# A change to a kernel

A Trainium2 kernel in raw Bass. Each change is traced through the code before it is run; then its result is given, and at the end why.

## The inputs

From the reference program:

~~~python
D_MODEL = 1024
BATCH = 1
SEQ = 512
DEPTH = 1
RMS_EPS = 1e-6
NEG_INF = -1e30
S5_WIDTH = D_MODEL // 2
S5_GROUP = 16
S5_GROUPS = S5_WIDTH // S5_GROUP
S5_STATE = 64
N_Q_HEADS = 16
N_KV_HEADS = 4
HEAD_DIM = 64
Q_PER_KV = N_Q_HEADS // N_KV_HEADS
WINDOW = 128
ATTN_BLOCK = 128
N_BUCKETS = 32
MAX_DISTANCE = 128
PEER_HEADS = 8
PEER_KEY_DIM = 128
N_SUB_KEYS = 128
N_EXPERTS = N_SUB_KEYS * N_SUB_KEYS
PEER_TOPK = 16
PEER_TOKEN_BLOCK = 128
Q_WIDTH = N_Q_HEADS * HEAD_DIM
KV_WIDTH = N_KV_HEADS * HEAD_DIM
GATE_WIDTH = 2 * D_MODEL
IN_WIDTH = S5_WIDTH + Q_WIDTH + 2 * KV_WIDTH + GATE_WIDTH
DEPTH_2 = 2
A_HEADS = 4
A_QK_DIM = 64
A_V_DIM = 2 * A_QK_DIM
B_Q_HEADS = 8
B_KV_HEADS = 2
B_HEAD_DIM = 64
BAND_BLOCK = 128
C_HEADS = 4
C_Q_RANK = 384
C_KV_RANK = 256
C_NOPE_DIM = 128
C_ROPE_DIM = 64
C_V_DIM = 128
ROPE_THETA = 10000.0
Q_BLOCK = 128
MIX_WIDTH = 512
N_BRANCH = 3
D_FF = 2816
EPS = 1e-6
NEG_INF_2 = -1e30
A_QK_COLS = A_HEADS * 2 * A_QK_DIM
def setup_inputs(seed=0):
    out = dict(first_inputs(seed))
    for name, value in second_inputs(seed + 1).items():
        if name != "x":
            out[name + "_2"] = value
    return out
def setup_inputs(seed=0):
    import zlib
    import numpy as np
    out = dict(_drawn_inputs(seed))
    spreads = {}
    factors = {'ln1_g': 7.16,
     'b_gate': 8.0,
     's5_lambda_re': 8.0,
     's5_log_step': 2.674,
     's5_b_re': 3.605,
     's5_b_im': 3.636,
     's5_c_re': 3.603,
     's5_c_im': 3.57,
     'q_norm_g': 8.0,
     'k_norm_g': 8.0,
     'rel_bias_table': 5.329,
     'attn_sinks': 8.0,
     'ln2_g': 8.0,
     'peer_w_query': 2.982,
     'peer_sub_keys': 2.987,
     'peer_u': 3.305,
     'peer_v': 2.954,
     'b_gate_2': 8.0,
     'b_sinks_2': 25.291,
     'c_q_norm_2': 8.0,
     'c_kv_norm_2': 8.0,
     'a_subln_2': 4.993,
     'ffn2_norm_2': 4.389}
    for name, (base, spread) in spreads.items():
        noise = np.random.default_rng([zlib.crc32(name.encode()), seed]).standard_normal(out[name].shape)
        drawn = base * np.exp(spread * noise) if base else spread * noise
        out[name] = __import__('jax').numpy.asarray(drawn.astype(out[name].dtype))
    for name, factor in factors.items():
        out[name] = (out[name] * factor).astype(out[name].dtype)
    return out
~~~

## The kernel

This version passes the check below. Parts that the changes do not touch are left out, as marked.

~~~python
from contextlib import ExitStack
import numpy as np
import concourse.bass as bass
from concourse import mybir
F32 = mybir.dt.float32
F32R = mybir.dt.float32r
U32 = mybir.dt.uint32
ALU = mybir.AluOpType
ACT = mybir.ActivationFunctionType
AX = mybir.AxisListType
P = 128
T = 512
D = 1024
KD = D // P
# ... lines 15 to 18 left out
S5_TILES = 16
S5_CH = 4
S5_GROUPS = 2 * S5_TILES
LAG = 8
STEPS = T // LAG
HEADS1, KV1 = 16, 4
PEER_H, TOPK, SUBK = 8, 16, 128
PICKS = PEER_H * TOPK
FF = 22
# ... lines 28 to 31 left out
WINDOW = 2 * TOPK
# ... lines 33 to 38 left out
STAGES_1 = {
    "u": whole(4, 8), "q": whole(8, 8), "k": whole(2, 8), "v": whole(2, 8), "gate_s": whole(6, 8) + [[(0, 4), (4, 8)]] * 2, "glu": whole(8, 4),
# ... lines 41 to 45 left out
    "in_a": whole(12, 8), "gate_a": whole(8, 8), "in_b0": whole(4, 8), "br_a": whole(8, 4),
    "in_b": whole(2, 8), "gate_b": whole(8, 8), "br_b": whole(8, 4),
    "in_c": [[(0, 4), (4, 8)]] * 2 + whole(4, 8), "uq": whole(8, 3), "ukv": whole(4, 2), "uv": [[(0, 8)], [], [], []], "gate_c": whole(8, 8), "br_c": whole(8, 4),
    "out": whole(8, 8), "up2": FFN_UP, "down2": FFN_DOWN,
}
# ... lines 51 to 57 stand in the diff
        self.first = []
        self.loads = []
        for j, parts in enumerate(chunks):
            if j % share:
                self.first.append(self.first[-1])
                continue
            self.first.append(len(self.loads))
            self.loads += [(k0, k0 + share * (k1 - k0)) for k0, k1 in parts]
        self.tiles = len(self.loads)
    def block(self, j):
        return j % self.share * (self.chunks[j][0][1] if self.share > 1 else 0)
# ... lines 69 to 76 left out
AT_1, TILES_1, CHUNKS_1 = places(STAGES_1, 0)
# ... lines 78 to 88 left out
        self.sem, self.before, self.per = sem, before, per
    def at(self, n, l, extra=0):
        if l is None:
            return n + extra
        if l is END:
            return self.before + DEPTH * self.per + n + extra
        return l * self.per + (self.before + n) + extra
# ... lines 96 to 99 left out
def build(nc, d):
    ctx = ExitStack()
    with ctx:
        base = (nc.sbuf_base + 511) // 512 * 512
        top = [base]
        def at(name, shape, dt, offset):
            return nc.alloc_sbuf_tensor_at(name, shape, dt, offset=offset)
# ... lines 107 to 117 left out
        work = sb("work", [P, 4, T])
# ... lines 119 to 178 left out
        place = lambda n: mark + 4 * T * n
# ... lines 180 to 182 left out
        u_step = at("u_step", [P, S5_GROUPS, STEPS], F32, place(4))
        y_step = at("y_step", [P, S5_GROUPS, STEPS], F32, place(4))
        brow = work[0:HEADS1, 3, 0:3 * P]
        tabs = at("tabs", [32, HEADS1 + 3 * P], F32, place(9))
        nmask = at("nmask", [HEADS1, 3 * P], F32, place(10))
        c_im = at("c_im", [P, S5_TILES, 32], F32, place(11))
        bin_ = at("bin", [P, 2, S5_TILES, 16], F32, place(12))
        btmp = at("btmp", [P, S5_TILES, 16], F32, place(13))
        grow_a = at("grow_a", [P, S5_TILES, 4 * 16], F32, place(12))
        grow_b = at("grow_b", [P, S5_TILES, 4 * 16], F32, place(14))
        to_state = at("to_state", [P, 2, S5_TILES, P], F32, place(8))
        s5_scan = at("s5_scan", [P, 2, S5_TILES, STEPS], F32, place(8))
        s5_h = at("s5_h", [P, 2, S5_TILES, STEPS], F32, place(12))
# ... lines 196 to 202 stand in the diff
        assert place(33) <= limit
        c_neg = rstd[:].rearrange("p (t c) -> p t c", c=32)
        d_col = at("d_col", [P, S5_GROUPS], F32, late + 2048)
        powers = at("powers", [P, 2, 3, S5_TILES], F32, late + 2048 + 4 * S5_GROUPS)
        a = Area(mark)
        sgh = a("sgh", [P, S5_CH, T], F32R)
        sgl = a("sgl", [P, S5_CH, T], F32R)
        gate1 = a("gate1", [P, KD, T])
        gate_s = at("gate_s", [P, KD, T], F32, base)
        start_c = at("start_c", [P, S5_TILES, STEPS], F32, base + 4 * 4 * T)
        start_s = at("start_s", [P, S5_TILES, STEPS], F32, base + 4 * 6 * T)
# ... lines 214 to 256 left out
        row_tiles = {**{f"{c}{b}": t[:, b, :] for c, t in (("o", rows_o), ("x", rows_x), ("w", rows_w)) for b in range(4)},
                     "work": flat_row(work), "raw": flat_row(raw)}
        RING_ROWS = ["o0", "o1", "o2", "o3", "work", "w1", "w3", "w0", "w2", "x0", "x1", "x2", "x3"]
        FIRST_ROWS = RING_ROWS[:5] + ["raw", "w1", "w3", "x0", "x2", "w0", "w2", "x1", "x3"]
        row_of = FIRST_ROWS + [RING_ROWS[n % len(RING_ROWS)] for n in range(NB * PICKS - len(FIRST_ROWS))]
        row_use = [row_of[:n + 1].count(r) for n, r in enumerate(row_of)]
        row_last = [max([m for m in range(n) if row_of[m] == r], default=None) for n, r in enumerate(row_of)]
        RAW_FREE = 1 + row_of.index("raw")
        ROWS_W_FREE = 1 + max(n for n, r in enumerate(row_of) if r[0] == "w" and r != "work")
        psum = ctx.enter_context(nc.psum_tensor("bank", [P, 8 * T], F32))
        bank = [psum[:, i * T:(i + 1) * T] for i in range(8)]
# ... lines 268 to 273 stand in the diff
            return ctx.enter_context(nc.semaphore(name))
        w_loaded = [sem(f"w_loaded{i}") for i in range(RAWS)]
        w_hi = sig("w_hi", 0, 2 * FFN_HI + sum(AT_L[s].tiles for s in HI_STAGES))
        w_split = sig("w_split", TILES_1, TILES_L)
        product = sig("product", TILES_1, done_in_layer(TILES_L))
# ... lines 279 to 322 left out
        s5_zero = sem("s5_zero")
        s5_neg = sem("s5_neg")
# ... lines 325 to 328 left out
        s5_copied = sem("s5_copied")
        s5_lags = sem("s5_lags")
        s5_lag_read = sem("s5_lag_read")
        s5_lagged = sem("s5_lagged")
        s5_in = sem("s5_in")
        s5_in_read = sem("s5_in_read")
        s5_state = sem("s5_state")
        s5_c_powers = sem("s5_c_powers")
        s5_out = sem("s5_out")
        s5_gelu = sem("s5_gelu")
        s5_y_out = sem("s5_y_out")
        s5_y_in = [sem(f"s5_y_in{j}") for j in range(S5_CH)]
# ... lines 341 to 386 left out
        def item_1(i):
            pair, rest = divmod(i, 4)
            g, m = divmod(rest, 2)
            return 2 * pair + m, g
        def item_b(i):
            pair, rest = divmod(i, 2 * NB)
# ... lines 393 to 415 left out
        def _(sp):
            sp.dma_start(c1[:], d["cols1"]).then_inc(c1_loaded, 16)
            for n in range(2):
                half = slice(n * KD // 2, (n + 1) * KD // 2)
                sp.dma_start(x[:, half, :], d["xT"].rearrange("(k p) t -> p k t", p=P)[:, half, :]).then_inc(x_loaded[n], 16)
# ... lines 421 to 440 left out
            sp.dma_start(c_re[:], d["s5_c"][:, 0:S5_TILES * 32].rearrange("p (t c) -> p t c", c=32)).then_inc(loaded, 16)
            sp.dma_start(c_im[:], d["s5_c"][:, S5_TILES * 32:].rearrange("p (t c) -> p t c", c=32)).then_inc(loaded, 16)
# ... lines 443 to 448 left out
            sp.wait_ge(*read_at(AT_1["br_s"], 7, None))
# ... lines 450 to 455 left out
            with sp.Fori(0, DEPTH) as l:
                def base_row(name, r):
                    return l * (total_rows[name] * P) + r * P
                def stage_l(stage, source):
                    a_ = AT_L[stage]
# ... lines 461 to 465 left out
                def ffn(up, down):
                    a_, r = AT_L[up], per["w8_l"]
# ... lines 468 to 473 left out
                    a_, r = AT_L[down], per["w2_l"]
# ... lines 475 to 496 left out
                sp.dma_start(d["out"][k * P:(k + 1) * P, :], xn_out[:, k, :]).then_inc(stored, 16)
            sp.wait_ge(stored, 16 * KD)
        @block.gpsimd
        def _(gp):
            gp.memset(ones[:], 1.0).then_inc(made, 1)
# ... lines 502 to 508 stand in the diff
                for c0 in range(0, w, step):
                    c = slice(c0, min(c0 + step, w))
                    last = gp.tensor_tensor(wl[:, slot, c], raw[:, rslot, c], f32(wh[:, slot, c]), ALU.subtract)
                return last
            def split(n, l, nblk, extra=0, turns=0, behind_fetch=0):
# ... lines 514 to 516 left out
                if l is not None or n >= RING:
                    gp.wait_ge(product.sem, product.at(done(n + 1 - RING, l), l, extra))
# ... lines 519 to 521 left out
                gp.wait_ge(w_loaded[rslot], landed if l is None else l * (16 * TILES_L // RAWS) + landed + turns)
# ... lines 523 to 525 left out
                if behind_fetch:
                    high.then_inc(high_written.sem, 1)
                    gp.wait_ge(high_written.sem, high_written.at(behind_fetch, l))
                else:
                    gp.drain()
                low_half(slot, rslot, w).then_inc(w_split.sem, 1)
            def stage(at_, l):
                for n, (k0, k1) in enumerate(at_.loads):
                    split(at_.tile0 + n, l, k1 - k0)
            def fetch(n):
                if n == 0 or n == TOPK:
                    gp.wait_ge(p_pick, n // TOPK + 1)
                elif n % WINDOW == 0:
                    gp.wait_ge(p_pick, n // WINDOW + 2)
                if row_of[n] == "raw":
                    gp.wait_ge(w_split.sem, w_split.at(TILES_1, None))
                if row_last[n] is not None:
                    gp.wait_ge(p_mixed, row_last[n] + 1)
                elif row_of[n] == "x0":
                    gp.wait_ge(x_half_read, 1)
                elif row_of[n] in ("w1", "w3"):
                    gp.wait_ge(product.sem, product.at(TILES_1 - 2, None))
                elif row_of[n] == "w0":
                    gp.wait_ge(product.sem, product.at(TILES_1, None))
# ... lines 550 to 563 left out
            gp.wait_ge(p_mixed, ROWS_W_FREE)
            with gp.Fori(0, DEPTH) as l:
                def rest(tile, hi, nblk, extra=0):
                    slot, rslot = (TILES_1 + tile) % RING, (TILES_1 + tile) % RAWS
                    w = nblk * P
                    gp.wait_ge(w_hi.sem, w_hi.at(hi + 1, l, extra))
                    low_half(slot, rslot, w).then_inc(w_split.sem, 1)
                def ffn(up, down, hi):
                    a_ = AT_L[up]
# ... lines 573 to 592 left out
        def _(pe):
            def linear(at_, j, l, operand, ready=None, extra=(0, 0), share=(0, 1)):
                b, k_use = chunk_bank(at_, j)
                if share[0] == 0 and (l is not None or k_use > 0):
                    pe.wait_ge(acc_read[b].sem, acc_read[b].at(k_use, l, extra[1]))
                last = at_.chunks[j][-1][1] - 1
                for n, (k0, k1) in enumerate(at_.chunks[j]):
                    tile = at_.tile0 + at_.first[j] + n
                    slot = (tile if l is None else TILES_1 + tile) % RING
                    if share[0] == 0:
                        pe.wait_ge(w_split.sem, w_split.at(tile + 1, l, extra[0]))
                    step = (k1 - k0) // share[1] if share[1] > 1 else k1 - k0
                    for k in range(k0 + share[0] * step, k0 + (share[0] + 1) * step):
                        if ready and j == 0:
                            signal, first = ready
                            pe.wait_ge(signal.sem, signal.at(first + k + 1, l))
                        c = slice((at_.block(j) + k - k0) * P, (at_.block(j) + k - k0 + 1) * P)
                        ah, al = operand(k)
                        pe.matmul(bank[b][:], wh[:, slot, c], ah, start=k == 0, stop=False)
                        pe.matmul(bank[b][:], wh[:, slot, c], al, start=False, stop=False)
                        mm = pe.matmul(bank[b][:], wl[:, slot, c], ah, start=False, stop=k == last)
                    if share[0] == share[1] - 1:
                        mm.then_inc(product.sem, 1)
            def first_two(at_, l, ready):
# ... lines 617 to 621 left out
                for k in range(KD):
                    pe.wait_ge(ready[0].sem, ready[0].at(ready[1] + k + 1, l))
# ... lines 624 to 632 left out
            def normed(k):
# ... lines 634 to 636 left out
            def pair(h, lo):
                return lambda k: (h[:, k, :], lo[:, k, :])
# ... lines 639 to 656 left out
            def sum_squares(l):
# ... lines 658 to 660 left out
                pe.matmul(total[:], ones[:], square_sum, start=True, stop=True).then_inc(summed.sem, 1)
# ... lines 662 to 680 left out
            def value_linear(at_, j0, l, operand):
                part = at_.chunks[j0:j0 + NB]
# ... lines 683 to 714 left out
            ready = normed_ready()
            first_two(AT_1["u"], None, ready)
            for j in range(2, 4):
                linear(AT_1["u"], j, None, normed)
            pe.wait_ge(loaded, LOADS)
            wait_turn(None)
# ... lines 721 to 786 stand in the diff
                pe.wait_ge(qk_square, j + 1)
                if j < 8:
                    for qb in range(NB):
                        c = HEADS1 * qb + 2 * j
                        mm = pe.matmul(score[0][:, c:c + 2], qk_work[j % 2][:, qb * P:(qb + 1) * P], halves[:, 0:P:64], start=True, stop=True)
                else:
                    if j > 8:
# ... lines 794 to 803 stand in the diff
                linear(AT_1["br_s"], j, None, pair(sgh, sgl), ready)
                if j < 2:
                    head_sums(8 + j)
            pe.wait_ge(qk_done, 2)
            pe.wait_ge(bias_in, 16)
            s0, pairs = 0, HEADS1 * NB // 2
            def turn_1(i):
                pe.wait_ge(prob_ready.sem, prob_ready.at(i + 1, None))
                wait_turn(None)
                for b in range(1 - item_1(i)[1], NB):
                    mm = pe.transpose(turn[:, b * P:(b + 1) * P], p_tile_1(i)[:, b * P:(b + 1) * P], ident[:])
# ... lines 815 to 857 left out
            ready = operand_ready(8)
            for j in range(8):
                linear(AT_1["out"], j, None, pair(mixh1, mixl1), ready)
            ready = normed_ready()
# ... lines 862 to 931 left out
            for q in range(WINDOWS):
                tc, part = divmod(q, 4)
# ... lines 934 to 950 left out
            with pe.Fori(0, DEPTH) as l:
                use = Counter(**ONE_AHEAD)
                def ffn(up, down):
                    ready = normed_ready()
# ... lines 955 to 963 left out
                    ready = operand_ready(FF)
# ... lines 965 to 967 left out
                ready = normed_ready()
# ... lines 969 to 1000 left out
                pe.wait_ge(turn_read.sem, turn_read.at(use["turn"], l))
                pe.wait_ge(total_read.sem, total_read.at(use["total"], l))
# ... lines 1003 to 1060 left out
                pe.wait_ge(total_read.sem, total_read.at(use["total"], l))
# ... lines 1062 to 1066 left out
                for j in range(8):
                    linear(AT_L["uq"], j, l, pair(chh, chl), (xn_ready, a0))
                    if j == 0:
                        pe.wait_ge(turn_read.sem, turn_read.at(use["turn"], l))
# ... lines 1071 to 1106 left out
                ready = operand_ready(8)
# ... lines 1108 to 1113 left out
        def _(act):
# ... lines 1115 to 1119 left out
            def norm(n, l, source, ready, width, hi, beside):
                for k in range(n):
# ... lines 1122 to 1125 left out
                    act.activation(work[:, use["sqbuf"] % 2, :], source(k), ACT.Square).then_inc(sq_ready.sem, 1)
# ... lines 1127 to 1132 left out
                act.wait_ge(summed.sem, summed.at(use.next("total"), l))
                inverse_root(rstd[:], total[:], width).then_inc(total_read.sem, 1)
# ... lines 1135 to 1138 left out
            def high_and_square(k, l, gain, ready, warmed=True):
                act.wait_ge(*ready)
# ... lines 1141 to 1144 left out
                act.activation(work[:, k % 2, :], x[:, k, :], ACT.Square).then_inc(sq_ready.sem, 1)
# ... lines 1146 to 1150 left out
            def root(l):
                act.wait_ge(summed.sem, summed.at(use.next("total"), l))
                inverse_root(rstd[:], total[:], D).then_inc(total_read.sem, 1)
            def token_root(l):
                act.wait_ge(turned.sem, turned.at(use.next("turn"), l))
                inverse_root(v_scale, turn[:, 0:NB], D).then_inc(turn_read.sem, 1)
# ... lines 1157 to 1184 left out
            def copy_turn(dst, l, src=None):
                act.wait_ge(turned.sem, turned.at(use.next("turn"), l))
                act.activation(dst, turn[:] if src is None else src, ACT.Copy).then_inc(turn_read.sem, 1)
# ... lines 1188 to 1209 left out
            steps_y = d["y_scratch"].rearrange("(g c) (a n) -> a c g n", c=16, a=LAG)
            for j in range(S5_CH):
                act.wait_ge(*whole_at(AT_1["u"], j, None))
# ... lines 1213 to 1215 left out
                act.wait_ge(*read_at(AT_1["u"], j, None))
# ... lines 1217 to 1219 left out
            act.activation(c_neg, c_im[:], ACT.Copy, scale=-1.0).then_inc(s5_neg, 1)
            def read_beside(i):
                stage, jj = BESIDE_S5[i]
                if stage == "gate_s":
                    gate(AT_1["gate_s"], jj, None, gate_s[:, jj, :], cs[:, jj:jj + 1])
                    return
                dst = {"q": q1[:, jj, :], "k": q1[:, (8 + jj) % 10, :], "v": work[:, 2 + jj % 2, :]}[stage]
                b, _k = chunk_bank(AT_1[stage], jj)
                act.wait_ge(*whole_at(AT_1[stage], jj, None))
                act.activation(dst, bank[b][:], ACT.Copy).then_inc(acc_read[b].sem, 1)
# ... lines 1230 to 1236 stand in the diff
                for a_ in range(LAG):
                    act.dma_start(u_step[16 * a_:16 * a_ + 16, :, :], steps_u[a_]).then_inc(s5_u_in, 16)
            def shift_lags():
# ... lines 1240 to 1265 stand in the diff
                    act.wait_ge(brow_ready, 1)
# ... lines 1267 to 1283 stand in the diff
                act.wait_ge(*read_at(AT_1["q" if j < 8 else "k"], j if j < 8 else j - 8, None))
                if j >= 2:
                    act.wait_ge(qk_sum, j - 1)
                act.activation(qk_work[j % 2], q1[:, j, :], ACT.Square).then_inc(qk_square, 1)
            def query_root():
                act.wait_ge(qk_sum, 8)
                act.activation(q_rms[:], score[0][:, 0:HEADS1 * NB], ACT.Sqrt, bias=eps[:], scale=1.0 / 64).then_inc(qk_root, 1)
            def key_root(j):
                act.wait_ge(qk_sum, j + 1)
                act.activation(qk_work[2 + j % 2], score[(j + 1) % 2][:], ACT.Sqrt, bias=eps[:], scale=1.0 / 64).then_inc(qk_root, 1)
            for j in range(2):
                head_squares(j)
            for j in range(4):
                act.wait_ge(*whole_at(AT_1["glu"], 2 * j + 1, None))
# ... lines 1298 to 1300 left out
                act.activation(work[:, j % 2, :], bank[b][:], ACT.Tanh, scale=0.5).then_inc(acc_read[b].sem, 1)
# ... lines 1302 to 1309 left out
            act.wait_ge(*whole_at(AT_1["br_s"], 7, None))
            pairs = HEADS1 * NB // 2
            for j in range(pairs + 5):
# ... lines 1313 to 1326 left out
                if j >= 5 and j % 4 == 1:
                    m = (j - 5) // 4
                    if m == 0:
                        act.wait_ge(*read_at(AT_1["br_s"], 7, None))
# ... lines 1331 to 1336 left out
            act.wait_ge(summed.sem, summed.at(use.next("total"), None))
            act.activation(token_rms[:], total[:, 0:NB], ACT.Sqrt, bias=eps[:], scale=1.0 / D).then_inc(total_read.sem, 1)
            for j in range(8):
                b, _k = chunk_bank(AT_1["query"], j)
                act.wait_ge(*whole_at(AT_1["query"], j, None))
                act.activation(qp[:, j, :], bank[b][:], ACT.Copy).then_inc(acc_read[b].sem, 1)
            def gate_exp(q):
                act.wait_ge(p_best, q + 2)
                cols = slice(q * WINDOW, (q + 1) * WINDOW)
                act.activation(pgate[:, cols], pgate[:, cols], ACT.Exp).then_inc(p_exp, 1)
# ... lines 1347 to 1391 left out
            with act.Fori(0, DEPTH) as l:
# ... lines 1393 to 1407 left out
                def ffn(up, down, following):
# ... lines 1409 to 1411 left out
                    with act.Fori(0, 11) as i:
                        for p in range(2):
                            ba, ka = chunk_bank(at_, 2 * p)
                            act.wait_ge(acc_read[ba].sem, acc_read[ba].at(ka + 1, l, i))
                            act.activation(work[:, p, :], work[:, p, :], ACT.Silu).then_inc(silu_ready.sem, 1)
# ... lines 1417 to 1446 left out
                batch(BATCH_A, BANKS_A, l, lambda k: oraw[:, k, :], lambda k: (total_read.sem, total_read.at(use["total"] - 3 + k, l)),
# ... lines 1448 to 1527 left out
        def _(dve):
# ... lines 1529 to 1538 left out
            def norm(n, l, src, gain, emit):
                first = use["xn"]
                use.next("xn", n)
                for k in range(n + 1):
                    if k < n:
                        if k == 0:
                            dve.wait_ge(total_read.sem, total_read.at(use.next("total"), l))
# ... lines 1546 to 1569 left out
            def low_and_add(k, l, gain):
# ... lines 1571 to 1573 left out
                if k > 0:
                    dve.wait_ge(sq_ready.sem, sq_ready.at(n, l))
                    dve.tensor_tensor(square_sum, work[:, 0, :] if k == 1 else square_sum, work[:, k % 2, :], ALU.add).then_inc(sq_added.sem, 1)
# ... lines 1577 to 1595 left out
            def normalise(t, l, slot, w, sink):
                dve.wait_ge(exp_ready.sem, exp_ready.at(t + 1, l))
                s_, r_ = stat[:, 8 + slot:9 + slot], stat[:, 24 + slot:25 + slot]
# ... lines 1599 to 1605 left out
                dve.tensor_scalar(work[:, slot, 0:w], work[:, slot, 0:w], r_, None, ALU.mult).then_inc(prob_ready.sem, 1)
# ... lines 1607 to 1693 left out
            dve.wait_ge(turned.sem, turned.at(use.next("turn"), None))
            dve.tensor_tensor(brow, turn[0:HEADS1, 0:3 * P], nmask[:], ALU.add).then_inc(turn_read.sem, 1)
# ... lines 1696 to 1700 left out
            for k in range(8):
                c_, s_ = turns[:, 0, k, :], turns[:, 1, k, :]
# ... lines 1703 to 1731 left out
            dve.tensor_copy(s5_decay[:], kk.unsqueeze(2).to_broadcast([P, S5_TILES, STEPS]))
            settle()
            dve.memset(s5_decay[:, :, 0:1], 0.0)
            diagonal = work[96:P, 0, :].rearrange("p (g c) -> p g c", c=16)
            grid = [32, S5_GROUPS, 16]
            dve.tensor_tensor(diagonal, d_col[96:P, :].unsqueeze(2).to_broadcast(grid),
# ... lines 1738 to 1744 stand in the diff
            settle()
            dve.memset(stat[:, 62:63], 0.0).then_inc(s5_lag_read, 1)
            flat = lambda t_: t_.rearrange("p t n -> p (t n)")
# ... lines 1748 to 1758 stand in the diff
                settle()
            for ri in range(2):
                dve.tensor_tensor_scan(flat(s5_scan[:, ri, :, :]), flat(s5_decay[:]), flat(s5_z[:, ri, :, :]), 0.0, ALU.mult, ALU.add)
            for ri in range(2):
                dve.memset(s5_h[:, ri, :, 0:1], 0.0)
            settle()
            c_, s_ = start_c[:, :, 0:STEPS - 1], start_s[:, :, 0:STEPS - 1]
            z2, z3 = (s5_scan[:, ri, :, 0:STEPS - 1] for ri in range(2))
            h_re, h_im = (s5_h[:, ri, :, 1:STEPS] for ri in range(2))
            t0, t1 = (s5_z[:, ri, :, 0:STEPS - 1] for ri in range(2))
            dve.tensor_tensor(h_re, c_, z2, ALU.mult)
# ... lines 1770 to 1778 left out
            for half in range(2):
                r, ch = slice(64 * half, 64 * half + 64), slice(16 * half, 16 * half + 16)
                p_, q_ = (powers[r, ri, 0, :].unsqueeze(2).to_broadcast([64, S5_TILES, 16]) for ri in range(2))
                ta, tb = (t_[r, :, 0:16] for t_ in temps)
                d0, d1 = (c_pow[r, ri, :, 0, :] for ri in range(2))
                dve.tensor_tensor(d0, c_re[r, :, ch], p_, ALU.mult)
                dve.tensor_tensor(ta, c_neg[r, :, ch], q_, ALU.mult)
                dve.tensor_tensor(d1, c_neg[r, :, ch], p_, ALU.mult)
                dve.tensor_tensor(tb, c_re[r, :, ch], q_, ALU.mult)
                settle()
                dve.tensor_tensor(d0, d0, ta, ALU.add)
                dve.tensor_tensor(d1, d1, tb, ALU.subtract)
            settle()
# ... lines 1792 to 1797 stand in the diff
                settle()
            def key_norm(j):
                root = qk_work[2 + j % 2]
                dve.wait_ge(qk_root, j - 8 + 2)
                dve.reciprocal(root, root)
                settle()
                dve.scalar_tensor_tensor(q1[:, j, :], q1[:, j, :], cs[:, 32:33], root, ALU.mult, ALU.mult).then_inc(qk_done, 1)
            for j in range(4):
                dve.wait_ge(*read_at(AT_1["glu"], 2 * j + 1, None))
                t_ = work[:, 2 + j % 2, :]
# ... lines 1808 to 1819 left out
            for j in range(8):
                dve.wait_ge(*read_at(AT_1["gate_s"], j, None))
# ... lines 1822 to 1831 left out
            for t in range(pairs // 2 + 3):
# ... lines 1833 to 1857 left out
                if t >= 4 and t % 2 == 0:
                    dve.wait_ge(summed.sem, summed.at(use.next("total"), None))
                    split(total[:], q1h[:, (t - 4) // 2, :], attended_low((t - 4) // 2)).then_inc(total_read.sem, 1)
# ... lines 1861 to 1874 left out
            for j in range(8):
                dve.wait_ge(*read_at(AT_1["gate_a"], j, None))
# ... lines 1877 to 1887 left out
            dve.wait_ge(total_read.sem, total_read.at(use.next("total"), None))
# ... lines 1889 to 1931 left out
            def pick_experts(q, heads=both):
# ... lines 1933 to 1948 left out
                cols = slice(q * WINDOW + heads[0] * TOPK, q * WINDOW + (heads[-1] + 1) * TOPK)
                e0, e1 = (eid[:, k, hs, :].rearrange("p h k -> p (h k)") for k in range(2))
                dve.scalar_tensor_tensor(expert[:, cols], e0, float(SUBK), e1, ALU.mult, ALU.add).then_inc(p_pick, 1)
# ... lines 1952 to 1963 left out
            def add_block(tc):
                dve.wait_ge(p_turn, tc + 1)
                for h in range(2):
                    part = x[:, 4 * h:4 * h + 4, tc * P:(tc + 1) * P]
# ... lines 1968 to 2010 left out
            for half in range(2):
                dve.wait_ge(p_turn, NB + half)
                for k in range(4 * half, 4 * half + 4):
                    c = PEER_OUT + k
                    part = x[:, k, (NB - 1) * P:NB * P]
                    dve.tensor_tensor(part, part, duo[(NB - 1) % 2][:, k * P:(k + 1) * P], ALU.add).then_inc(acc_read[c % 4].sem, 1)
# ... lines 2017 to 2021 left out
            with dve.Fori(0, DEPTH) as l:
                use = Counter()
                def rstd_ready():
                    dve.wait_ge(total_read.sem, total_read.at(use.next("total"), l))
# ... lines 2026 to 2031 left out
                def ffn(up, down, gain):
# ... lines 2033 to 2037 left out
                    with dve.Fori(0, 11) as i:
                        for p in range(2):
                            a_, h_ = work[:, p, :], work[:, 2 + p, :]
# ... lines 2041 to 2046 left out
                            cols = bass.ds(i * (2 * T) + p * T, T)
                            split(h_, hhf[:, cols], hlf[:, cols]).then_inc(op_ready.sem, 1)
# ... lines 2049 to 2053 left out
                def branch(br, first):
                    for j in range(8):
                        dve.wait_ge(gate_ready.sem, gate_ready.at("abc".index(br) * KD + j + 1, l))
# ... lines 2057 to 2087 left out
                def head_out(c):
                    dve.wait_ge(summed.sem, summed.at(use.next("total"), l))
                    split(total[:], oh[:, c, :], ol[:, c, :]).then_inc(total_read.sem, 1)
# ... lines 2091 to 2129 left out
                for s in range(18):
# ... lines 2131 to 2154 left out
                    if s > 1 and s % 4 == 1:
                        dve.wait_ge(summed.sem, summed.at(use.next("total"), l))
                        dve.tensor_copy(oraw[:, (s - 2) // 4, :], total[:]).then_inc(total_read.sem, 1)
# ... lines 2158 to 2267 left out
def tiles(w, cols=None):
# ... lines 2269 to 2280 left out
def layout(i):
# ... lines 2282 to 2292 left out
    glu = np.arange(1024).reshape(2, 4, P).transpose(1, 0, 2).reshape(-1)
# ... lines 2294 to 2302 left out
    for ri, (bn, cn) in enumerate((("s5_b_re", "s5_c_re"), ("s5_b_im", "s5_c_im"))):
        bv, cv = g(bn)[0], g(cn)[0].transpose(0, 2, 1)
        for half in range(2):
# ... lines 2306 to 2364 left out
def kernel(**inputs):
# ... lines 2366 to 2374 left out
    d["u_scratch"], d["y_scratch"] = (nc.dram_tensor(n, (S5_GROUPS * 16, T), F32, kind="Internal").ap() for n in ("u_scratch", "y_scratch"))
# ... lines 2376 to 2378 left out
~~~

## The check

Each version is built for the chip and then run in the instruction-level simulator with its race detector on. The run must end, and the outputs must be finite and agree with the reference within bounds. A version can fail by a data race, a semaphore race, a deadlock, NaN or inf, wrong values, a read of memory that it has not written, or a refusal by the build. The simulator fills memory that was never written with NaN and refuses most reads of bytes that still belong to an earlier tile. The race detector takes semaphore waits and drains, with what follows from them, as order. Queue order serves between TensorE's matmuls and transposes, except in the row-tile case below; on another engine it does not order a compute instruction's write after an earlier compute instruction's read, whatever the distance. It also counts as data races, when nothing orders them, two engines on one PSUM bank and 32-partition quadrant, reads included; two matmuls from different row tiles of one tiling mode into one bank and quadrant; and two Pool instructions in which different Q7 cores both read or both write the same 16 partitions, the cores being counted from each operand's start partition. A wait on an engine's compute instruction covers its earlier compute instructions. Most reads of SBUF or PSUM bytes last written under another tensor's name are refused, padding included.

## Change 1, to the kernel above

~~~diff
--- before.py
+++ after.py
@@ -51,7 +51,7 @@
 FFN_HI = 2 * FF + 8 * len(W2_PARTS) - RING
 HI_STAGES = ("in_b", "in_c", "ukv", "uv", "out")
 BESIDE_S5 = [("q", j) for j in range(8)] + [("k", j) for j in range(2)] + [("v", j) for j in range(2)] + [("gate_s", j) for j in range(8)]
-TURN_AFTER, LAGS_AFTER, IN_AFTER, OUT_AFTER = (1, 2, 3, 4), 5, (6, 7), (13, 14)
+TURN_AFTER, LAGS_WITH, IN_WITH, OUT_WITH = (2, 3), (4, 5), 6, (15, 16, 17)
 class Place:
     def __init__(self, tile0, chunk0, chunks, share):
         self.tile0, self.chunk0, self.chunks, self.share = tile0, chunk0, chunks, share
@@ -196,7 +196,7 @@
         qk_tiles = at("qk_tiles", [P, 4, T], F32, place(8))
         b_pow = at("b_pow", [P, 2, S5_TILES, LAG, 16], F32, place(16))
         c_pow = at("c_pow", [P, 2, S5_TILES, LAG, 16], F32, place(16))
-        lagged = at("lagged", [P, LAG * 16, S5_GROUPS], F32, place(24))
+        lagged = at("lagged", [P, LAG, S5_GROUPS, 16], F32, place(24))
         yh = at("yh", [P, S5_CH, T], F32R, place(24))
         yl = at("yl", [P, S5_CH, T], F32R, place(28))
         c_re = at("c_re", [P, S5_TILES, 32], F32, place(32))
@@ -268,6 +268,9 @@
         duo = [psum[:, 2 * i * T:2 * (i + 1) * T] for i in (0, 1)]
         summing = psum[:, 6 * T:8 * T]
         score, turn, total = bank[4:6], bank[6], bank[7]
+        four = (turn, total, score[0], score[1])
+        in_banks = ((score[0], score[1]), (total, turn))
+        out_banks = ((turn, total), (score[0], score[1]))
         def sig(name, before, per):
             return Signal(ctx.enter_context(nc.semaphore(name)), before, per)
         def sem(name):
@@ -502,7 +505,7 @@
             gp.memset(tick[:], 0.0).then_inc(made, 1)
             gp.memset(eps[:], EPS).then_inc(made, 1)
             gp.iota(iota[:], [[1, TOPK]], base=0, channel_multiplier=0, allow_small_or_imprecise_dtypes=True)
-            gp.memset(lagged[:, 0:(LAG - 1) * 16, :], 0.0).then_inc(s5_zero, 1)
+            gp.memset(lagged[:, 0:LAG - 1, :, :], 0.0).then_inc(s5_zero, 1)
             gp.wait_ge(made, 3)
             def low_half(slot, rslot, w):
                 step = 2 * P
@@ -721,66 +724,73 @@
             pe.matmul(turn[0:HEADS1, 0:3 * P], tabs[:, 0:HEADS1], tabs[:, HEADS1:], start=True, stop=True).then_inc(turned.sem, 1)
             def turn_powers(n):
                 ri, q = divmod(n, 4)
-                if n >= 2:
-                    pe.wait_ge(s5_copied, n - 1)
+                if n >= 4:
+                    pe.wait_ge(s5_copied, n - 3)
                 for t in range(4 * q, 4 * q + 4):
-                    mm = pe.transpose((turn, total)[n % 2][:, t % 4 * P:(t % 4 + 1) * P],
+                    mm = pe.transpose(four[n % 4][:, t % 4 * P:(t % 4 + 1) * P],
                                       b_pow[:, ri, t, :, :].rearrange("p j c -> p (j c)"), ident[:])
                 mm.then_inc(s5_turned, 1)
-            def lag_matrices():
-                pe.wait_ge(s5_copied, 8)
-                pe.wait_ge(s5_neg, 1)
-                for t in range(S5_TILES):
-                    for ri in range(2):
-                        mm = pe.matmul(turn[:, t * 32:(t + 1) * 32], b_pow[:, ri, t, :, :].rearrange("p j c -> p (j c)"),
-                                       (c_re, c_neg)[ri][:, t, :], start=ri == 0, stop=ri == 1)
-                mm.then_inc(s5_lags, 1)
+            def lag_matrix(t):
+                if t == 0:
+                    pe.wait_ge(s5_copied, 8)
+                    pe.wait_ge(s5_neg, 1)
+                for ri in range(2):
+                    mm = pe.matmul(turn[:, t * 32:(t + 1) * 32], b_pow[:, ri, t, :, :].rearrange("p j c -> p (j c)"),
+                                   (c_re, c_neg)[ri][:, t, :], start=ri == 0, stop=ri == 1)
+                if t == S5_TILES - 1:
+                    mm.then_inc(s5_lags, 1)
             def steps_in(half):
                 if half == 0:
                     pe.wait_ge(s5_u_in, 16 * LAG)
                 else:
-                    pe.wait_ge(s5_in_read, 1)
+                    pe.wait_ge(s5_lag_read, 1)
                 for t in range(8 * half, 8 * half + 8):
                     for ri in range(2):
                         for h in range(2):
-                            mm = pe.matmul(score[ri][64 * h:64 * h + 64, t % 8 * STEPS:(t % 8 + 1) * STEPS],
+                            mm = pe.matmul(in_banks[half][ri][64 * h:64 * h + 64, t % 8 * STEPS:(t % 8 + 1) * STEPS],
                                            to_state[:, ri, t, 64 * h:64 * h + 64], u_step[:, 2 * t + h, :], start=True, stop=True)
                 mm.then_inc(s5_in, 1)
-            def steps_out(half):
-                if half == 0:
-                    pe.wait_ge(s5_lag_read, 1)
+            def step_out(t):
+                if t == 0:
                     pe.wait_ge(s5_lagged, 16 * (LAG - 1))
+                    pe.wait_ge(s5_in_read, 2)
                     pe.wait_ge(s5_state, 1)
                     pe.wait_ge(s5_c_powers, 1)
+                cols = slice(t % 8 * STEPS, (t % 8 + 1) * STEPS)
+                for h in range(2):
+                    g = 2 * t + h
+                    pe.matmul(out_banks[t // 8][h][:, cols], lagged[:, :, g, :], u_step[:, g, :], start=True, stop=False)
+                for ri in range(2):
+                    for h in range(2):
+                        r = 64 * h
+                        mm = pe.matmul(out_banks[t // 8][h][:, cols], c_pow[r:r + 64, ri, t, :, :].rearrange("p a c -> p (a c)"),
+                                       s5_h[r:r + 64, ri, t, :], start=False, stop=ri == 1)
+                if t % 8 == 7:
+                    mm.then_inc(s5_out, 1)
+            for i, (stage, jj) in enumerate(BESIDE_S5):
+                if i in LAGS_WITH:
+                    for n in range(KD):
+                        linear(AT_1[stage], jj, None, normed, share=(n, KD))
+                        lag_matrix(LAGS_WITH.index(i) * KD + n)
+                elif i == IN_WITH:
+                    for half in range(2):
+                        steps_in(half)
+                        linear(AT_1[stage], jj, None, normed, share=(half, 2))
+                elif i in OUT_WITH:
+                    for n in range(KD):
+                        linear(AT_1[stage], jj, None, normed, share=(n, KD))
+                        m = OUT_WITH.index(i) * KD + n
+                        for t in range(m * S5_TILES // (3 * KD), (m + 1) * S5_TILES // (3 * KD)):
+                            step_out(t)
                 else:
-                    pe.wait_ge(s5_gelu, 2)
-                for t in range(8 * half, 8 * half + 8):
-                    cols = slice(t % 8 * STEPS, (t % 8 + 1) * STEPS)
-                    for h in range(2):
-                        g = 2 * t + h
-                        pe.matmul((turn, total)[h][:, cols], lagged[:, :, g], u_step[:, g, :], start=True, stop=False)
-                    for ri in range(2):
-                        for h in range(2):
-                            r = 64 * h
-                            mm = pe.matmul((turn, total)[h][:, cols], c_pow[r:r + 64, ri, t, :, :].rearrange("p a c -> p (a c)"),
-                                           s5_h[r:r + 64, ri, t, :], start=False, stop=ri == 1)
-                mm.then_inc(s5_out, 1)
-            for i, (stage, jj) in enumerate(BESIDE_S5):
-                linear(AT_1[stage], jj, None, normed)
+                    linear(AT_1[stage], jj, None, normed)
                 if i in TURN_AFTER:
-                    n = 2 * TURN_AFTER.index(i)
-                    if n == 0:
+                    if i == TURN_AFTER[0]:
                         pe.wait_ge(s5_powers, 1)
                         pe.wait_ge(turn_read.sem, turn_read.at(1, None))
                         pe.wait_ge(total_read.sem, total_read.at(1, None))
-                    turn_powers(n)
-                    turn_powers(n + 1)
-                if i == LAGS_AFTER:
-                    lag_matrices()
-                if i in IN_AFTER:
-                    steps_in(IN_AFTER.index(i))
-                if i in OUT_AFTER:
-                    steps_out(OUT_AFTER.index(i))
+                    for n in range(4):
+                        turn_powers(4 * TURN_AFTER.index(i) + n)
             pe.wait_ge(s5_gelu, 4)
             values(2, None, lambda f: work[:, 2 + f, :], AT_1["v"], 0)
             def head_sums(j):
@@ -794,10 +804,13 @@
                         pe.wait_ge(qk_root, j - 8)
                     mm = pe.matmul(score[(j + 1) % 2][:], halves[:], qk_work[j % 2], start=True, stop=True)
                 mm.then_inc(qk_sum, 1)
-            pe.wait_ge(s5_in_read, 2)
             ready = operand_ready(4)
+            for half in range(2):
+                for j in range(4):
+                    linear(AT_1["glu"], j, None, pair(yh, yl), ready, share=(half, 2))
             for j in range(8):
-                linear(AT_1["glu"], j, None, pair(yh, yl), ready)
+                if j >= 4:
+                    linear(AT_1["glu"], j, None, pair(yh, yl), ready)
                 head_sums(j)
             ready = operand_ready(4)
             for j in range(8):
@@ -1230,7 +1243,7 @@
             def copy_powers(n):
                 ri, q = divmod(n, 4)
                 act.wait_ge(s5_turned, n + 1)
-                act.activation(to_state[:, ri, 4 * q:4 * q + 4, :].rearrange("p t s -> p (t s)"), (turn, total)[n % 2][:],
+                act.activation(to_state[:, ri, 4 * q:4 * q + 4, :].rearrange("p t s -> p (t s)"), four[n % 4][:],
                                ACT.Copy).then_inc(s5_copied, 1)
             def load_steps():
                 act.wait_ge(s5_u_out, 16 * S5_CH)
@@ -1240,26 +1253,35 @@
                 act.wait_ge(s5_zero, 1)
                 act.wait_ge(s5_lag_read, 1)
                 for a_ in range(LAG - 1):
-                    act.dma_start(lagged[0:16 * (a_ + 1), 16 * a_:16 * a_ + 16, :],
-                                  lagged[16 * (LAG - 1 - a_):P, 16 * (LAG - 1):, :]).then_inc(s5_lagged, 16)
+                    act.dma_start(lagged[0:16 * (a_ + 1), a_, :, :], lagged[16 * (LAG - 1 - a_):P, LAG - 1, :, :]).then_inc(s5_lagged, 16)
             def gelu_steps(half):
                 act.wait_ge(s5_out, half + 1)
                 part = y_step[:, 16 * half:16 * half + 16, :].rearrange("p (t h) n -> p h t n", h=2)
                 for h in range(2):
-                    act.activation(part[:, h, :, :], (turn, total)[h][:].rearrange("p (t n) -> p t n", n=STEPS), ACT.Gelu).then_inc(s5_gelu, 1)
-            def store_steps():
-                act.wait_ge(s5_gelu, 4)
+                    act.activation(part[:, h, :, :], out_banks[half][h][:].rearrange("p (t n) -> p t n", n=STEPS), ACT.Gelu).then_inc(s5_gelu, 1)
+            def store_steps(half):
+                act.wait_ge(s5_gelu, 2 * half + 2)
+                gs = slice(16 * half, 16 * half + 16)
                 for a_ in range(LAG):
-                    act.dma_start(steps_y[a_], y_step[16 * a_:16 * a_ + 16, :, :]).then_inc(s5_y_out, 16)
-            def load_features():
-                act.wait_ge(s5_y_out, 16 * LAG)
-                for j in range(S5_CH):
+                    act.dma_start(steps_y[a_][:, gs, :], y_step[16 * a_:16 * a_ + 16, gs, :]).then_inc(s5_y_out, 16)
+            def load_features(half):
+                act.wait_ge(s5_y_out, 16 * LAG * (half + 1))
+                for j in (2 * half, 2 * half + 1):
                     act.dma_start(y_feat[:, j, :], d["y_scratch"][j * P:(j + 1) * P, :]).then_inc(s5_y_in[j], 16)
             for i in range(len(BESIDE_S5)):
                 if BESIDE_S5[i] == ("gate_s", 0):
                     act.wait_ge(s5_state, 1)
                 elif BESIDE_S5[i] == ("v", 1):
                     act.wait_ge(bias_out, 16)
+                elif i == OUT_WITH[1]:
+                    gelu_steps(0)
+                    store_steps(0)
+                elif i == OUT_WITH[2]:
+                    load_features(0)
+                    gelu_steps(1)
+                    store_steps(1)
+                elif i == OUT_WITH[2] + 2:
+                    load_features(1)
                 read_beside(i)
                 if i == 0:
                     load_steps()
@@ -1267,17 +1289,10 @@
                     act.dma_start(d["bias_rows"].rearrange("h (q m) -> h q m", q=P),
                                   brow.unsqueeze(1).to_broadcast([HEADS1, P, 3 * P])).then_inc(bias_out, 16)
                 if i in TURN_AFTER:
-                    n = 2 * TURN_AFTER.index(i)
-                    copy_powers(n)
-                    copy_powers(n + 1)
-                if i == IN_AFTER[1]:
+                    for n in range(4):
+                        copy_powers(4 * TURN_AFTER.index(i) + n)
+                if i == IN_WITH:
                     shift_lags()
-                if i in OUT_AFTER:
-                    gelu_steps(OUT_AFTER.index(i))
-                if i == OUT_AFTER[1]:
-                    store_steps()
-                if i == OUT_AFTER[1] + 2:
-                    load_features()
             for f in range(2):
                 copy_turn(v1[:, :, f * P:(f + 1) * P], None, turn[:].rearrange("p (b e) -> p b e", b=NB))
             def head_squares(j):
@@ -1738,7 +1753,7 @@
                               ident[96:P, P - 16:P].unsqueeze(1).to_broadcast(grid), ALU.mult)
             settle()
             dve.wait_ge(s5_lags, 1)
-            lag_0 = lagged[:, 16 * (LAG - 1):, :].rearrange("p c g -> p g c")
+            lag_0 = lagged[:, LAG - 1, :, :]
             summed_lags = turn.rearrange("p (g c) -> p g c", c=16)
             dve.tensor_copy(lag_0[0:96], summed_lags[0:96])
             dve.tensor_tensor(lag_0[96:P], summed_lags[96:P], diagonal, ALU.add)
@@ -1748,11 +1763,12 @@
             for half in range(2):
                 tiles_ = slice(8 * half, 8 * half + 8)
                 c_, s_, z0, z1 = (flat(t_) for t_ in (start_c[:, tiles_, :], start_s[:, tiles_, :], s5_z[:, 0, tiles_, :], s5_z[:, 1, tiles_, :]))
+                b0, b1 = in_banks[half]
                 dve.wait_ge(s5_in, half + 1)
-                dve.tensor_tensor(z0, c_, score[0][:], ALU.mult)
-                dve.tensor_tensor(z1, s_, score[0][:], ALU.mult)
-                dve.tensor_tensor(work[:, 0, :], s_, score[1][:], ALU.mult)
-                dve.tensor_tensor(work[:, 1, :], c_, score[1][:], ALU.mult).then_inc(s5_in_read, 1)
+                dve.tensor_tensor(z0, c_, b0[:], ALU.mult)
+                dve.tensor_tensor(z1, s_, b0[:], ALU.mult)
+                dve.tensor_tensor(work[:, 0, :], s_, b1[:], ALU.mult)
+                dve.tensor_tensor(work[:, 1, :], c_, b1[:], ALU.mult).then_inc(s5_in_read, 1)
                 settle()
                 dve.tensor_tensor(z0, z0, work[:, 0, :], ALU.add)
                 dve.tensor_tensor(z1, z1, work[:, 1, :], ALU.subtract)
@@ -1792,6 +1808,7 @@
             for k, (a_, b_) in enumerate(((0, 1), (0, 2), (0, 4))):
                 grow(k, lags(c_pow, a_, b_), lags(c_pow, b_, 2 * b_), 16 * b_, temps, (ALU.add, ALU.subtract))
             dve.memset(stat[:, 62:63], 0.0).then_inc(s5_c_powers, 1)
+            dve.wait_ge(s5_out, 2)
             for j in range(S5_CH):
                 dve.wait_ge(s5_y_in[j], 16)
                 split(y_feat[:, j, :], yh[:, j, :], yl[:, j, :]).then_inc(op_ready.sem, 1)
~~~

### Trace

1. The hunks in diff order.
   - Constants: powers after q2 and q3, lag matrices inside q4 and q5, state input inside q6, output inside gate_s 3 to 5.
   - `lagged`: same bytes, reshaped to lag, group, channel.
   - Bank tables: `four` = 6, 7, 4, 5; `in_banks` = (4, 5), (7, 6); `out_banks` = (6, 7), (4, 5).
   - Pool memset: new index only.
   - PE: power copies rotate over four banks; lag, input and output matmuls interleave with `linear(..., share=...)`.
   - PE glu: chunks 0 to 3 split by K half; `wait_ge(s5_in_read, 2)` moves to `step_out(0)`.
   - ACT: copies from `four`, lag DMAs by lag, GELU, stores and loads by half, new call places.
   - DVE: `lag_0` index, `in_banks`, a new `wait_ge(s5_out, 2)`.

2. Do the shares accumulate correctly? For i=4, 5 and 15, 16, 17 the chunks are q4, q5, gate_s 3, 4, 5. All are single parts (0, 8), as gate_s is `whole(6, 8)` before its two split chunks. With share (n, 8), step=1 and k=n; start falls at k=0, stop at k=7, and product rises once, in share 7. For i=6, shares (0, 2) and (1, 2) give k 0..3 and 4..7. For glu, step is 2. The interleaved matmuls go to banks 4 to 7, so no start flag touches an open accumulator bank. These sums are complete.

3. Are all lag and output tiles covered? Lag: indices 0*8+0 through 1*8+7, so t=0..15. Output: m=0 gives an empty range, m=1 gives t=0, m=11 gives t=7, m=23 gives t=15. `s5_out` therefore rises during i=16 (n=3) and i=17 (n=7). ACT waits for value 1 before `read_beside(16)` and 2 before `read_beside(17)`. PE reuses an accumulator bank four chunks later, so chunk 16 needs the read of 12 and 17 that of 13, both already issued. No cycle arises there.

4. Bank reuse. `turn_powers(4..7)` wait for copies 1..4. `lag_matrix(0)` waits for all 8 copies, freeing banks 4 to 7. `steps_in(0)` uses 4 and 5; `steps_in(1)` uses 7 and 6 after `s5_lag_read`, when DVE has finished with bank 6. `step_out(0)` waits for `s5_in_read` 2, covering all four. GELU 0 reads 6 and 7 while PE writes 4 and 5. Later `values` and `head_sums` follow `wait_ge(s5_gelu, 4)`. The removed glu wait is thus covered.

5. Stores and loads by half. `store_steps(0)` issues 8 DMAs of groups 0..15; `load_features(0)` waits for 128 before `store_steps(1)` is issued, so no later increment can fill that count. Rows 0..255 are exactly groups 0..15. The second load waits for 256. GELU 1 writes y_step groups 16..31, disjoint from the first store. The place of `y_feat` is in left-out lines.

6. Does `yh` overwrite live `lagged`? `yh` and `yl` occupy places 24 to 31, the bytes of `lagged`. DVE can now get `s5_y_in[0]` before output half 1 ends, but `dve.wait_ge(s5_out, 2)` stands before the splits. That closes it.

7. Lag shape: DMA a_ copies partitions 16(7−a_)..127 of lag 7 into partitions 0..16(a_+1)−1 of lag a_; the operand `lagged[:, :, g, :]` has 128 columns in lag, channel order, as before. Legal and equal in value.

8. glu by halves: j=0 waits op_ready for k=0, 1 in half 0 and 2, 3 in half 1; the other chunks follow on PE. Four weight tiles are held open together; this asks RING to be at least 4, and RING is on a left-out line.

9. What went with the old `if n >= 2: pe.wait_ge(s5_copied, n - 1)`? It ordered PE behind ACT, so its side orders matter. `to_state` starts at place(8): 2*16*128*4 = 16384 bytes, places 8 to 15. Its tenants include `tabs` (9), `nmask` (10), `c_im` (11) and `bin` (12). Copy n=3 writes ri=0, t=12..15, bytes 12*512=6144 to 8191, which is precisely place(11): `c_im`.

10. Who reads `c_im` last? ACT: `act.activation(c_neg, c_im[:], ACT.Copy, scale=-1.0).then_inc(s5_neg, 1)`. Copy 3 is an ACT write after an ACT read, and by the check ACT queue order does not order that pair. In the old code `turn_powers(3)` waited for `s5_copied` 2; that copy follows c_neg on ACT, and a wait on it covers c_neg. ACT then waited for `s5_turned` 4. The pair was ordered.

11. Is it ordered now? n=3 is issued after q2 with no `s5_copied` wait. ACT instructions between c_neg and copy 3 are printed: reads 0..2, `load_steps` (waiting `s5_u_out`, the u stores), the bias DMA with `brow_ready`, copies 0..2. None waits for `s5_neg` or an own completion after c_neg. On PE, q0..q2 are chunks 4..6 after u's four, so with four accumulator banks their `acc_read` waits are only for u reads, which precede c_neg. `turn_read` 1 and `total_read` 1 come from earlier work; `s5_powers` comes from DVE, whose left-out lines show no wait on `s5_neg`. The first printed `pe.wait_ge(s5_neg, 1)` is in `lag_matrix(0)`, during i=4, too late.

12. Copies 4 to 7 write places 12 to 15. These are DVE tenants, ordered through `s5_powers`; `tabs` and `nmask` are ordered by `turn_read`. Only place(11) loses its order.

13. Weighing: the sums, banks and halves hold. The forecast fault is the write-after-read on `c_im` against copy 3, unordered on any schedule unless an unseen DVE line waits on ACT. Values would likely still be right, so the race detector is what would stop the run. A ring smaller than 4 or the place of `y_feat` are lesser possibilities.

Verdict before the run: it fails with a data race (chance of passing: 33 in 100).

### Result

The version was refused by the build.

~~~text
AssertionError: matmul: the stationary operand (lhsT) lowers to [[4096, 128], [512, 8], [1, 16]], which must be a [K, M] pattern with exactly one free dimension (got 3 dims including the partition dim); slice or rearrange lhsT so its free dims merge (the compiler back end: "RHS AP can only have one free dimension")
  line 2393, in kernel: build(nc, d)
  line 595, in build: @block.tensor
  line 784, in _: step_out(t)
  line 762, in step_out: pe.matmul(out_banks[t // 8][h][:, cols], lagged[:, :, g, :], u_step[:, g, :], start=True, stop=False)
~~~

## Trying a fix

The build refuses the stationary operand `lagged[:, :, g, :]` in `step_out`: after the partition pair `[4096, 128]`, the pairs `[512, 8]` and `[1, 16]` remain. They would merge only if one lag's 16 channels spanned 512 elements, but they span 16. The declaration `[P, LAG, S5_GROUPS, 16]` sets this off. A repair has to give one step across 128 columns. `[P, LAG * 16, S5_GROUPS]` gives step 32, keeps each lag's 512 elements together for memset and DMAs, and needs five matching lines. No other printed stationary slice has the slip: `b_pow` and `c_pow` merge. The refusal also hid the `c_im` hazard of steps 9 to 11. `wait_ge(s5_neg, 1)` before the first transposes restores that order through `s5_turned`, while keeping the four-bank rotation.

~~~diff
--- before.py
+++ after.py
@@ -197,5 +197,5 @@
         b_pow = at("b_pow", [P, 2, S5_TILES, LAG, 16], F32, place(16))
         c_pow = at("c_pow", [P, 2, S5_TILES, LAG, 16], F32, place(16))
-        lagged = at("lagged", [P, LAG, S5_GROUPS, 16], F32, place(24))
+        lagged = at("lagged", [P, LAG * 16, S5_GROUPS], F32, place(24))
         yh = at("yh", [P, S5_CH, T], F32R, place(24))
         yl = at("yl", [P, S5_CH, T], F32R, place(28))
@@ -506,5 +506,5 @@
             gp.memset(eps[:], EPS).then_inc(made, 1)
             gp.iota(iota[:], [[1, TOPK]], base=0, channel_multiplier=0, allow_small_or_imprecise_dtypes=True)
-            gp.memset(lagged[:, 0:LAG - 1, :, :], 0.0).then_inc(s5_zero, 1)
+            gp.memset(lagged[:, 0:(LAG - 1) * 16, :], 0.0).then_inc(s5_zero, 1)
             gp.wait_ge(made, 3)
             def low_half(slot, rslot, w):
@@ -760,5 +760,5 @@
                 for h in range(2):
                     g = 2 * t + h
-                    pe.matmul(out_banks[t // 8][h][:, cols], lagged[:, :, g, :], u_step[:, g, :], start=True, stop=False)
+                    pe.matmul(out_banks[t // 8][h][:, cols], lagged[:, :, g], u_step[:, g, :], start=True, stop=False)
                 for ri in range(2):
                     for h in range(2):
@@ -787,4 +787,5 @@
                 if i in TURN_AFTER:
                     if i == TURN_AFTER[0]:
+                        pe.wait_ge(s5_neg, 1)
                         pe.wait_ge(s5_powers, 1)
                         pe.wait_ge(turn_read.sem, turn_read.at(1, None))
@@ -1254,5 +1255,6 @@
                 act.wait_ge(s5_lag_read, 1)
                 for a_ in range(LAG - 1):
-                    act.dma_start(lagged[0:16 * (a_ + 1), a_, :, :], lagged[16 * (LAG - 1 - a_):P, LAG - 1, :, :]).then_inc(s5_lagged, 16)
+                    act.dma_start(lagged[0:16 * (a_ + 1), 16 * a_:16 * a_ + 16, :],
+                                  lagged[16 * (LAG - 1 - a_):P, 16 * (LAG - 1):, :]).then_inc(s5_lagged, 16)
             def gelu_steps(half):
                 act.wait_ge(s5_out, half + 1)
@@ -1754,5 +1756,5 @@
             settle()
             dve.wait_ge(s5_lags, 1)
-            lag_0 = lagged[:, LAG - 1, :, :]
+            lag_0 = lagged[:, 16 * (LAG - 1):, :].rearrange("p c g -> p g c")
             summed_lags = turn.rearrange("p (g c) -> p g c", c=16)
             dve.tensor_copy(lag_0[0:96], summed_lags[0:96])
~~~

The operand becomes one free pair, `[32, 128]`, in unchanged lag and channel order, and the tensor keeps its 16384 bytes per partition. All five printed index expressions agree. The `s5_neg` wait cannot close a cycle on printed lines, since ACT issues the `c_neg` copy before it reads q0. The remaining risk is what the refusal hid: the left-out place of `y_feat` against data live in output half 1, and `RING` for four open glu tiles. Chance of passing: 77 in 100.

The patched version passed the check.

The run confirms that the flattened `lagged` passes the build and that the patched version passes the check; it was not run on a chip. The patch cures the fault, but gives up the new `lagged` shape. No run tested the `s5_neg` wait alone. That the refusal "hid the `c_im` hazard" is likely but not shown, since it rests on left-out DVE lines. The wait could stand before `turn_powers(3)` instead, so that `turn_powers(0)` to `turn_powers(2)` would not depend on it.

## Why change 1 failed

The message states the rule: lhsT must be "a [K, M] pattern with exactly one free dimension". Two free dims merge only where the outer step equals the inner step times the inner count, here 1 * 16. Before the change, lag and channel were a single axis in `[P, LAG * 16, S5_GROUPS]`, so a slice at a fixed g had one step whatever the group.

On a chip. The build refuses this version, so no program exists and nothing reaches a chip.

The trace in hindsight. Step 7 went wrong: "the operand `lagged[:, :, g, :]` has 128 columns in lag, channel order, as before. Legal and equal in value." It counted the columns and never wrote the steps. The neighbouring operands flatten their dims with `rearrange("p j c -> p (j c)")` and `rearrange("p a c -> p (a c)")`; this slice had no such flattening, and its steps would not have allowed one.

Steps 9 to 11 found that `copy_powers(3)` overwrites place(11), where `c_im` lies, with no printed wait on `s5_neg` before it. No run shows this race: the build stopped first, and the patched version adds `pe.wait_ge(s5_neg, 1)` together with the layout, so the wait was not tested alone. The suspicion is likely sound. Step 13 and the verdict forecast a data race as what would stop the run; the build refused it first, on the operand that step 7 had passed.

Step 12's claim that only place(11) loses its order was not fully shown, since the DVE tenants rest on `s5_powers`, whose increment stands on a left-out line. Step 11 likewise says that the left-out DVE lines show no wait on `s5_neg`; lines that are not printed cannot show that.

To carry over. When a change reshapes a tensor that feeds a matmul as lhsT, write the [step, count] list of the new slice and check that its free dims merge into one; the right number of columns is not enough.
